# A change to a kernel

A Trainium2 kernel in raw Bass. Each change is traced through the code before it is run; then its result is given, and at the end why.

## The inputs

From the reference program:

~~~python
D_MODEL = 1024
BATCH = 1
SEQ = 256
DEPTH = 2
DEC_BATCH = 8
DEC_SEQ = 4
PAST_LEN = 256
PAGE_SIZE = 128
HEAD_DIM = 64
N_HEADS_A = D_MODEL // HEAD_DIM
MOBA_BLOCK = 256
MOBA_TOPK = 3
MOBA_QCHUNK = 128
DIL_GROUPS = ((128, 1), (512, 4), (2048, 16))
N_GROUPS_B = len(DIL_GROUPS)
N_HEADS_B = D_MODEL // (2 * HEAD_DIM)
W_MAX = max(w for w, _ in DIL_GROUPS)
ROT_DIM = HEAD_DIM // 4
ROPE_THETA = 500000.0
ATTN_SCALE = HEAD_DIM ** -0.5
D_FF = 2816
N_EXPERTS = 8
TOP_K = 2
D_FF_EXPERT = 3584
MOE_BLOCK = 128
N_A_LAYERS = DEPTH // 2
N_B_LAYERS = DEPTH - N_A_LAYERS
N_DENSE = (DEPTH + 1) // 2
N_MOE = DEPTH // 2
RMS_EPS = 1e-6
kernel_name = 'yoco_moba_dilated_moe_step'
~~~

The reference program's inputs, by name, type and shape:

~~~text
x_prompt: float32 [1, 256, 1024]
x_sample: float32 [8, 4, 1024]
cache_a_k: float32 [1, 20, 128, 16, 64]
cache_a_v: float32 [1, 20, 128, 16, 64]
cache_b_k: float32 [8, 256, 8, 64]
cache_b_v: float32 [8, 256, 8, 64]
page_table: int32 [8, 2]
norm_attn_a: float32 [1, 1024]
w_qkv_a: float32 [1, 1024, 3072]
qnorm_a: float32 [1, 64]
knorm_a: float32 [1, 64]
w_o_a: float32 [1, 1024, 1024]
norm_kv_b: float32 [1024]
w_kv_b: float32 [1024, 1024]
knorm_b: float32 [64]
norm_attn_b: float32 [1, 1024]
w_q_b: float32 [1, 1024, 1536]
qnorm_b: float32 [1, 64]
w_o_b: float32 [1, 512, 1024]
norm_ffn: float32 [2, 1024]
w_gu_dense: float32 [1, 1024, 5632]
w_down_dense: float32 [1, 2816, 1024]
w_router: float32 [1, 1024, 8]
w_gu_moe: float32 [1, 8, 1024, 7168]
w_down_moe: float32 [1, 8, 3584, 1024]
~~~

## The kernel

This version passes the check below. Parts that the changes do not touch are left out, as marked.

~~~python
import concourse.bass as bass
from concourse import mybir
from contextlib import ExitStack
F32 = mybir.dt.float32
F32R = mybir.dt.float32r
I32 = mybir.dt.int32
ALU = mybir.AluOpType
ACT = mybir.ActivationFunctionType
AXX = mybir.AxisListType.X
AXXY = mybir.AxisListType.XY
P = 128
D = 1024
KD = D // P
SEQ = 256
NSEQ, QLEN = 8, 4
NSAMP = NSEQ * QLEN
T = SEQ + NSAMP
PAST = 256
PAGE = 128
NPHYS = 20
DH = 64
HA, HB, GB = 16, 8, 3
# ... lines 23 to 30 left out
TB = [(0, P), (P, P), (2 * P, NSAMP)]
PIECE = 2048
RAW = 6
RING = 12
SPL = 3
QKV_P, WO_P, GU_P, DN_P, KV_P, QB_P, WOB_P = 12, 4, 22, 16, 4, 6, 2
PRE = QKV_P + WO_P + GU_P + DN_P + KV_P + QB_P + WOB_P
CAP, NG = 96, 3
HALF_W = (512, 384)
# ... lines 40 to 42 left out
PER = EXP_GU + EXP_DN
EXP_SIZE = [2048] * 16 + [1536] * 16 + [1024 * c for c in DN_CHUNKS]
EXP_AT = [sum(EXP_SIZE[:q]) for q in range(PER + 1)]
OVER = 5
CONST = {}
# ... lines 48 to 54 left out
NCONST = _at
# ... lines 56 to 69 left out
def build_program(nc, io):
    ctx = ExitStack()
    with ctx:
# ... lines 73 to 75 left out
        def sem(name):
            if name not in named:
                named[name] = ctx.enter_context(nc.semaphore(name))
            return named[name]
# ... lines 80 to 84 left out
        cst = sb("cst", [P, NCONST])
# ... lines 86 to 94 left out
        def con(name, rows=P):
# ... lines 96 to 142 left out
        KS, VS, RS = 4 * 4 * T, 4 * 1024, 4 * PIECE
        A = attention("a", HA, 1, MASK_A, dict(
# ... lines 145 to 147 left out
            vraw=[(False, 80000 + VS * i) for i in range(4)] + [(True, 4 * RS + VS * i) for i in range(4)]))
        B = attention("b", HB, GB, MASK_B, dict(
            q=0, k=13824, v=18432, pt=0, pvs=27648, p=49152, vT=62976, st=29696, qblk=78848, spt=85120, mask=86656, ps=4, units=UNITS_B,
            keys=[(True, 2 * RS + KS * i) for i in range(4)] + [(False, 30720 + KS * i) for i in range(4)],
            vraw=[(True, 2 * RS + 4 * KS + VS * i) for i in range(3)] + [(False, 67584 + VS * i) for i in range(2)]))
# ... lines 153 to 188 left out
        act = at("act", 36864, [P, NG, 32 * KE])
        pm4 = at("pm4", 47616, [P, 3, NG, P])
        pmt4 = at("pmt4", 52224, [P, NG, T])
        sg = at("sg", 58368, [P, NG, 512])
        xg = at("xg", 64512, [P, NG, 32 * KD])
        out_rows = at("out_rows", 70656, [P, NG, 256])
        htok = at("htok", 12288, [P, 3, D])
        mixed = [at("mixed0", 12288, [P, 3, D]), at("mixed1", 24576, [P, 3, D])]
        zeros = at("zeros", 92928, [P, NG, 256])
        am = at("am", 78848, [P, NG, 512])
        pm = at("pm", 86016, [P, 3, P])
        xgs = at("xgs", 89088, [P, D])
        out_toks = at("out_toks", 73728, [P, D])
        rw = sb("rw", [P, KD, NE])
# ... lines 203 to 209 stand in the diff
        gslot = at("gslot", 94944, [P, 3, NE])
        rowf = at("rowf", 93184, [P, 4, 3])
        rowi = at("rowi", 93312, [P, 4, 3], I32)
# ... lines 213 to 216 left out
        h_rows = nc.dram_tensor("h_rows", (NBLK + 1, CAP, D), F32, kind="Internal").ap()
        o_rows = nc.dram_tensor("o_rows", (NBLK + 1, CAP, D), F32, kind="Internal").ap()
        h_flat, o_flat = (x.rearrange("b s d -> (b s) d") for x in (h_rows, o_rows))
        def whole(rows, i):
            return rows[i].rearrange("s d -> (s d)").rearrange("(p n) -> p n", p=P)
        def block_rows(rows, n):
            return rows[bass.ds(n, 1)].rearrange("b s d -> (b s) d")
        T_E, T_H, T_N = 0, OVER + 1, 2 * OVER + 2
        pgt = sb("pgt", [1, 2 * NSEQ], I32)
        qs = sb("qs", [P, 2])
        psum = ctx.enter_context(nc.psum_tensor("psum", [P, 8, 512], F32))
        ps = [psum[:, i, :] for i in range(8)]
        def cols(w, lo, n):
            return w[:, lo:lo + n].rearrange("(k p) n -> p k n", p=P)
        W = []
        W += [cols(io["w_qkv_a"][0], 256 * i, 256) for i in range(QKV_P)]
        W += [cols(io["w_o_a"][0], 256 * i, 256) for i in range(WO_P)]
        for i in range(GU_P // 2):
            W += [cols(io["w_gu_dense"][0], o + 256 * i, 256) for o in (0, FF)]
        for i in range(DN_P):
            W += [cols(io["w_down_dense"][0][1408 * (i % 2):1408 * (i % 2 + 1), :], P * (i // 2), P)]
# ... lines 238 to 244 left out
        hi_ready, pieces_split, pieces_used = sem("hi_ready"), sem("pieces_split"), sem("pieces_used")
# ... lines 246 to 252 left out
        def split_hi(eng, p, size):
            eng.wait_ge(raw_loaded[p % RAW], 16 * (p // RAW + 1))
            if p >= SPL:
                eng.wait_ge(pieces_used, p - SPL + 1)
# ... lines 257 to 279 left out
        P_GU = P_WO + WO_P
# ... lines 281 to 285 left out
        tiles_b = (B["pieces"], 2, 38)
# ... lines 287 to 296 left out
        def gain(name, k):
            a, _ = CONST[name]
            return cst[:, a + k:a + k + 1]
# ... lines 300 to 306 stand in the diff
            loaded = sem(f"keys_loaded{z}")
            if n >= b["kring"]:
                eng.wait_ge(sem(f"scored_{tg}"), sample_scored(b, (n - b["kring"]) // 4))
            elif b["keys_after"][slot] is not None:
# ... lines 311 to 319 stand in the diff
            tg, nj = b["tag"], b["nj"]
            if z >= 1:
                eng.wait_ge(sem(f"scored_{tg}"), sample_scored(b, z - 1))
# ... lines 323 to 325 left out
        def query_block(eng, copy, b, gr):
            tg, nj, ng, groups = b["tag"], b["nj"], b["ng"], b["nj"] // 4
# ... lines 328 to 330 left out
            else:
                eng.wait_ge(sem(f"scored_{tg}"), sample_scored(b, groups - 1))
# ... lines 333 to 341 left out
        def _(eng):
            eng.dma_start(cst[:, G0:NCONST], io["const"][:, G0:NCONST]).then_inc(sem("gains_loaded"), 16)
            eng.dma_start(xT[:, 0:KD // 2, :], io["xT"][:, 0:KD // 2, :]).then_inc(sem("x_loaded"), 16)
            eng.dma_start(xT[:, KD // 2:KD, :], io["xT"][:, KD // 2:KD, :]).then_inc(sem("x_rest"), 16)
            eng.dma_start(cst[:, F0:F0 + P], io["const"][:, F0:F0 + P]).then_inc(sem("sum_loaded"), 16)
            for p in range(2):
                load_piece(eng, p, W[p])
            for lo, hi in ((0, F0), (F0 + P, G0)):
                eng.dma_start(cst[:, lo:hi], io["const"][:, lo:hi]).then_inc(sem("const_loaded"), 16)
            for p in range(2, RAW):
# ... lines 352 to 366 stand in the diff
            eng.wait_ge(sem("spv_done_a"), 2 * A["nj"])
            for p in range(P_WO + WO_P, PRE):
                load_piece(eng, p, W[p])
# ... lines 370 to 372 left out
            def expert_piece(e, q):
                lo, hi = P * EXP_AT[q], P * EXP_AT[q + 1]
                return io["w_moe"][bass.ds(e, 1), lo:hi].rearrange("e (p n) -> p e n", p=P)
            def expert_load(n, q, e):
                slot, size = q % RING, EXP_SIZE[q % PER]
                eng.dma_start(wexp[:, slot:slot + 1, 0:size], expert_piece(e, q % PER)).then_inc(exp_loaded[slot], 16)
# ... lines 379 to 381 left out
            for n in range(4):
                key_load(eng, B, n)
            eng.wait_ge(sem("normed_b"), B["nv"])
            for n in range(4, 2 * B["nj"]):
                key_load(eng, B, n)
            eng.wait_ge(sem("scored_b"), sample_scored(B, 0))
            eng.wait_ge(sem("spv_done_b"), 2 * B["nj"])
            for q in range(2, RING):
                if q < RAW:
                    eng.wait_ge(pieces_split, PRE - RAW + q + 1)
                else:
                    eng.wait_ge(pieces_used, PRE - SPL + (q - RAW) % SPL + 1 if q < RAW + SPL else PRE)
                expert_load(0, q, 0)
            def expert_loads(n, e, e_next, h_next, last=False):
                for q in range(RING, PER if last else PER + RING):
                    eng.wait_ge(pieces_used, PER * n + PRE + q - RING + 1)
                    expert_load(n, q, e if q < PER else e_next)
                    if q == RING + 2:
                        eng.wait_ge(sem("out_copied"), n + 1)
                        eng.dma_start(block_rows(o_rows, n), out_toks[0:CAP, :])\
# ... lines 402 to 408 stand in the diff
            for n in range(NE - 2):
                expert_loads(n, n, n + 1, n + 1)
            eng.wait_ge(sem("route_ready"), 3)
# ... lines 412 to 415 left out
            with eng.Else():
                with eng.Fori(0, OVER) as t:
                    e = entry(bass.ds(t + T_E, 1), NE - 1)
                    e_next = entry(bass.ds(t + T_E + 1, 1), NE - 1)
                    h_next = entry(bass.ds(t + T_H + 1, 1), NBLK - 1)
                    expert_loads(t + NE - 1, e, e_next, h_next)
                expert_loads(OVER + NE - 1, NE - 1, None, None, last=True)
            for i in range(6):
                c, half = i // 2, i % 2
                t0, w = TB[c]
                eng.wait_ge(sem("y_added"), i + 1)
                eng.dma_start(io["y"][t0:t0 + w, 512 * half:512 * half + 512], xtok[0:w, c, 512 * half:512 * half + 512])\
# ... lines 428 to 430 left out
        def _(eng):
            eng.dma_start(pgt[0:1, :], io["page_table"]).then_inc(sem("pages_loaded"), 16)
            eng.wait_ge(sem("x_loaded"), 16)
            for k in range(POOL_SQ):
                if k == KD // 2:
                    eng.wait_ge(sem("x_rest"), 16)
                nc.gpsimd.tensor_tensor(sq[:, k], xT[:, k], xT[:, k], ALU.mult).then_inc(sem("x_squared"), 1)
            eng.wait_ge(sem("pages_loaded"), 16)
            def cosine(b, r):
                eng.wait_ge(sem(f"gained_{b['tag']}"), r + 1)
                nc.gpsimd.tensor_tensor(b["dest"][r], b["gained"][r % 4], con("cos"), ALU.mult).then_inc(sem(f"waved_{b['tag']}"), 1)
            def sine(b, r):
                eng.wait_ge(sem(f"shuffled_{b['tag']}"), r + 1)
                nc.gpsimd.tensor_tensor(sq[:, 5 + r % 3], sq[:, 5 + r % 3], con("sin"), ALU.mult).then_inc(sem(f"waved_{b['tag']}"), 1)
            def store_keys(b, out):
                k0 = 8 if b is A else 0
                for half in range(2):
                    lo, hi = b["nj"] // 2 * half, b["nj"] // 2 * (half + 1)
                    eng.wait_ge(sem(f"finished_{b['tag']}"), k0 + hi)
                    eng.dma_start(out[P * lo:P * hi, :].rearrange("(j p) t -> p j t", p=P), b["kT"][:, lo:hi, :])\
# ... lines 451 to 453 left out
            def store_values(b, out):
                eng.wait_ge(sem(f"vtok_done_{b['tag']}"), b["nj"])
                eng.dma_start(out[0:SEQ, :].rearrange("(b p) n -> p b n", p=P), b["vtok"][:, 0:2, :]).then_inc(sem(f"v_stored_{b['tag']}"), 16)
                eng.dma_start(out[SEQ:T, :], b["vtok"][0:NSAMP, 2, :]).then_inc(sem(f"v_stored_{b['tag']}"), 16)
            def value_load(b, n):
                tg, slot = b["tag"], n % b["vring"]
                z, groups = n // 4, b["nj"] // 4
                seq, lo = 4 * (z // groups) + n % 4, 512 * (z % groups)
                loaded = sem(f"vraw_loaded{z}")
                if n >= b["vring"]:
                    eng.wait_ge(sem(f"spv_done_{tg}"), n - b["vring"] + 1)
                elif b["vraw_after"][slot] is not None:
# ... lines 466 to 480 stand in the diff
                value_load(A, n)
            store_keys(A, io["ak"])
            eng.wait_ge(sem("vtok_turned_a"), 4)
            clear_queries(A)
            for n in range(A["vring"], 2 * A["nj"]):
                value_load(A, n)
            store_values(A, io["av"])
# ... lines 488 to 495 left out
            eng.dma_start(rw[:, :, :], io["w_router"][0].rearrange("(k p) e -> p k e", p=P)).then_inc(sem("router_loaded"), 16)
# ... lines 497 to 507 left out
            eng.dma_start(B["mask"][:, :], io["mask_b"]).then_inc(sem("mask_loaded_b"), 16)
# ... lines 509 to 519 left out
            eng.wait_ge(pieces_split, B["pieces"] + (B["nrot"] + B["nv"]) // 2 + 2)
            new_keys(eng, nc.gpsimd.tensor_copy, B, 0)
            eng.wait_ge(sem("new_keys_b"), 1)
            eng.wait_ge(pieces_used, PRE - SPL + 1)
# ... lines 524 to 554 left out
            eng.wait_ge(sem("rows_ready"), 6)
            eng.wait_ge(sem("route_ready"), 2)
            for c in range(3):
                w = TB[c][1]
                for i in range(2):
                    nc.gpsimd.indirect_dma_start(h_flat, bass.IndirectOffsetOnAxis(ap=rowi[0:w, i, c:c + 1], axis=0),
                                                 htok[0:w, c, :], None).then_inc(sem("rows_moved"), 16)
            eng.wait_ge(sem("rows_moved"), 96)
            eng.wait_ge(sem("last_stored"), 16)
            for i in range(2):
                for c, (t0, w) in enumerate(TB):
                    nc.gpsimd.indirect_dma_start(mixed[i][0:w, c, :], None, o_flat,
                                                 bass.IndirectOffsetOnAxis(ap=rowi[0:w, 2 + i, c:c + 1], axis=0)).then_inc(sem("rows_moved"), 16)
            for b in "ab":
                eng.wait_ge(sem(f"k_stored_{b}"), 32)
                eng.wait_ge(sem(f"v_stored_{b}"), 32)
        @block.tensor
        def _(eng):
# ... lines 573 to 600 left out
            def project(b, tiles, sources):
                nrot, nt = b["nrot"], b["nrot"] + b["nv"]
# ... lines 603 to 658 left out
            def attend(b):
                tg, nj, ng = b["tag"], b["nj"], b["ng"]
                nt = b["nrot"] + b["nv"]
                out_bank = ps[b["s_bank"]]
                def bank_free(k, g):
                    u, ring = score_unit(b, k, g), len(b["score_banks"])
                    if u < ring:
                        bank = b["score_banks"][u]
                        if bank < 4:
                            eng.wait_ge(sem(f"normed_{tg}"), b["nv"] - 3 + (bank - nt) % 4)
# ... lines 669 to 732 left out
                def sample_values(k, z):
# ... lines 734 to 742 left out
                    for s in range(4):
                        n = 4 * z + s
                        slot = n % b["vring"]
# ... lines 746 to 786 left out
            def router(part):
                if part == 0:
                    eng.wait_ge(sem("router_scaled"), 1)
                eng.wait_ge(sem("added_wob"), 4 * part + 4)
# ... lines 791 to 794 left out
            def residual(p0, tiles, tag, b, early=False):
                kn, xh, xl, tg = b["nj"], b["ohi"], b["olo"], b["tag"]
                per, groups = tiles[1], kn // 4
                first = 4 * (groups - 1)
                for m in range(2) if early else range(KD):
# ... lines 800 to 806 left out
                    for k in range(first) if early else range(first if m < 2 else 0, kn):
                        if m == 0:
                            eng.wait_ge(sem(f"o_low_{tg}"), k + 1)
                            eng.wait_ge(sem(f"so_copied_{tg}"), groups + k // 4 + 1)
# ... lines 811 to 824 left out
            for k in range(KD):
                eng.wait_ge(sem("norm_lo_ready"), norm_count("norm_f", k))
                for t in range(4):
                    slot, c = (P_GU + t // 2) % SPL, (k * 2 + t % 2) * P
# ... lines 829 to 832 left out
            for i in range(1, GU_P // 2):
                for part in range(2):
# ... lines 835 to 840 left out
                    for s in range(2):
# ... lines 842 to 846 left out
                        ins.then_inc(tile_sem(tiles_gu, 4 * i + 2 * part + s), 1)
            for m in range(KD):
                for part in range(2):
# ... lines 850 to 862 left out
                    ins.then_inc(pieces_used, 1)
# ... lines 864 to 866 left out
            def turn_rows(i):
                half, c = i % 2, i // 2
                t0, w = TB[c]
                for u in range(4):
                    ins = nc.tensor.transpose(ps[ROW_BANK[i]][0:w, u * P:(u + 1) * P], xT[:, 4 * half + u, t0:t0 + w], con("ident"))
                ins.then_inc(sem("x_turned"), 1)
# ... lines 873 to 886 left out
            for c, (t0, w) in enumerate(TB):
                for d in range(c + 1):
                    wd = TB[d][1]
# ... lines 890 to 893 left out
            for d in range(3):
                wd = TB[d][1]
                ins = nc.tensor.matmul(ps[5][:, 0:8], con("ones", wd), sel[0:wd, 0, 8 * d:8 * d + 8], start=d == 0, stop=d == 2)
            ins.then_inc(sem("placed"), 1)
            def scatter():
                eng.wait_ge(sem("pmt_copied"), NG)
                eng.wait_ge(sem("last_copied"), 2)
                for c, (t0, w) in enumerate(TB):
                    if c == 2:
                        eng.wait_ge(sem("y_added"), 2)
                    for r in range(NG):
                        for j in range(4):
                            row = slice(32 * j, 32 * j + 32)
                            ins = nc.tensor.matmul(ps[j + 4 * (c % 2)][0:w, 0:256], pmt4[row, r, t0:t0 + w],
                                                   out_rows[row, r, :], start=r == 0, stop=r == NG - 1)
                    ins.then_inc(sem("scattered"), 1)
            def one_hot_turn(r):
                if r == 0:
                    eng.wait_ge(sem("one_hot"), 2)
                if r == 2:
                    eng.wait_ge(sem("pmt_copied"), 1)
# ... lines 915 to 943 stand in the diff
                for q in range(8, EXP_GU):
                    if q == 8:
                        eng.wait_ge(sem("x_rows"), 6)
                    if q == 16:
                        eng.wait_ge(sem("silu_done"), 6 * n + NG)
                    if q == 24:
                        eng.wait_ge(sem("gated_up"), 6 * n + NG)
                    gate_or_up(n, q)
# ... lines 952 to 958 left out
                for dq in range(EXP_DN):
                    q = EXP_GU + dq
                    take_expert(n, q)
                    if dq == 0:
                        eng.wait_ge(sem("act_ready"), 6 * n + NG)
                        eng.wait_ge(sem("out_copied"), n + 1)
                        if last:
                            eng.wait_ge(sem("pmt_copied"), NG)
                    for k in range(DN_CHUNKS[dq]):
                        if kk == 16:
                            eng.wait_ge(sem("act_ready"), 6 * n + 2 * NG)
                        for r in range(NG):
# ... lines 971 to 975 left out
                    ins.then_inc(pieces_used, 1)
            eng.wait_ge(sem("one_hot"), 1)
            eng.wait_ge(sem("rows_ready"), 6)
# ... lines 979 to 990 stand in the diff
                expert_begin(n + 1)
            eng.wait_ge(sem("route_ready"), 3)
            over = eng.value_load(tab[0:1, T_N:T_N + 1], min_val=0, max_val=OVER)
# ... lines 994 to 1003 left out
        def _(eng):
            eng.wait_ge(sem("gains_loaded"), 16)
            done = [0]
            def split_upto(p):
                while done[0] <= min(p, PRE - 1):
                    src = W[done[0]]
                    split_hi(eng, done[0], src.shape[1] * src.shape[2])
                    done[0] += 1
# ... lines 1012 to 1019 left out
            def project(b, tiles, gains):
                nrot, nt, tg = b["nrot"], b["nrot"] + b["nv"], b["tag"]
# ... lines 1022 to 1049 left out
            def attend(b):
# ... lines 1051 to 1064 left out
                        eng.wait_ge(sem(f"pt_turned_{tg}"), k - b["ps"] + 1)
# ... lines 1066 to 1087 left out
                def sample_high(z):
                    eng.wait_ge(sem("picked"), b["z0"] + z + 1)
                    t0, j0 = SEQ + 16 * (z // (nj // 4)), 4 * z % nj
# ... lines 1091 to 1186 left out
            split_upto(B["pieces"] + 2)
# ... lines 1188 to 1190 left out
            split_upto(PRE - 1)
# ... lines 1192 to 1198 left out
            def copy_row(i, scaled):
                half, c = i % 2, i // 2
                w = TB[c][1]
                rows = ps[ROW_BANK[i]][0:w, :]
                eng.wait_ge(sem("x_turned"), i + 1)
                if scaled:
                    nc.scalar.activation(htok[0:w, c, 512 * half:512 * half + 512], rows, ACT.Copy, scale=mst[0:w, c, 2:3]).then_inc(sem("rows_ready"), 1)
                else:
                    nc.scalar.activation(xtok[0:w, c, 512 * half:512 * half + 512], rows, ACT.Copy).then_inc(sem("x_rows"), 1)
            copy_row(0, False)
            copy_row(1, False)
            eng.wait_ge(sem("mst_ready"), 1)
            eng.wait_ge(sem("rows_summed"), 1)
            nc.scalar.activation(mst[:, 0:2, 1], ps[5][:, 0:2], ACT.Sqrt, bias=eps, scale=1.0 / D)
            nc.scalar.activation(mst[0:NSAMP, 2, 1:2], ps[5][0:NSAMP, 2:3], ACT.Sqrt, bias=con("eps", NSAMP), scale=1.0 / D).then_inc(sem("column_ready"), 1)
            eng.wait_ge(sem("row_factor"), 1)
            for i in range(6):
                copy_row(i, True)
            for i in range(2, 6):
                copy_row(i, False)
            def out_copy(i, tag):
                r0, nr = 2 * i, 2 - i
                nc.scalar.activation(out_rows[:, r0:r0 + nr, :].rearrange("p r d -> p (r d)"), ps[6 + i][:, 0:256 * nr], ACT.Copy)\
                    .then_inc(sem(tag), 1)
            def expert(n, last=False):
                def silu(half, r):
                    wd = HALF_W[half]
                    eng.wait_ge(pieces_used, PER * n + PRE + 16 * half + 8)
# ... lines 1227 to 1230 left out
                eng.wait_ge(pieces_used, PER * n + PRE)
                eng.wait_ge(sem("out_stored"), 16 * n + 16)
                for r in range(NG):
# ... lines 1234 to 1238 left out
                for r in range(NG):
                    silu(0, r)
                if last:
                    for r in range(NG):
                        eng.wait_ge(sem("one_hot_turned"), r + 1)
                        nc.scalar.activation(pmt4[:, r, :], ps[(6, 7, 6)[r]][:, 0:T], ACT.Copy).then_inc(sem("pmt_copied"), 1)
                for r in range(NG):
# ... lines 1246 to 1252 stand in the diff
            over = eng.value_load(tab[0:1, T_N:T_N + 1], min_val=0, max_val=OVER)
            def finish(last):
                expert(last, last=True)
                eng.wait_ge(pieces_used, PER * last + PER + PRE)
# ... lines 1257 to 1266 left out
        def _(eng):
# ... lines 1268 to 1270 left out
            def split_upto(p):
                while done[0] <= min(p, PRE - 1):
                    src = W[done[0]]
                    split_lo(eng, done[0], src.shape[1] * src.shape[2])
                    done[0] += 1
# ... lines 1276 to 1291 left out
            def project(b, tiles):
                nrot, nt, tg = b["nrot"], b["nrot"] + b["nv"], b["tag"]
                for m in range(nt + 3):
# ... lines 1295 to 1298 left out
                    if nrot <= m < nt:
                        eng.wait_ge(tile_sem(tiles, m), tile_count(tiles, m))
                        V.tensor_tensor(b["vT"][:, m - nrot], ps[m % 4][:, 0:T], b["rs"][:, 0], ALU.mult).then_inc(sem(f"normed_{tg}"), 1)
# ... lines 1302 to 1317 left out
                    if 0 <= m - 7 < nrot:
                        r = m - 7
                        eng.wait_ge(sem(f"spread_{tg}"), r + 1)
                        eng.wait_ge(sem(f"rotated_{tg}"), r + 1)
# ... lines 1322 to 1329 stand in the diff
                eng.wait_ge(sem(f"mask_loaded_{tg}"), 16)
                def masked_max(k, u):
                    st = b["st"][:, u % 4]
                    if ng > 1 and k >= b["ps"]:
                        eng.wait_ge(sem(f"pt_turned_{tg}"), k - b["ps"] + 1)
                    for g in range(ng):
                        eng.wait_ge(sem(f"scored_{tg}"), score_unit(b, k, g) + 1)
                        for i, (lo, hi) in enumerate(((0, P), (P, 384))):
                            at_ = ps[score_bank(b, k, g)][:, lo:hi]
                            out = at_ if ng == 1 else b["p"][:, k % b["ps"], g, lo:hi]
                            ins = V.tensor_tensor_reduce(out=out, in0=at_, in1=b["mask"][:, 384 * g + lo:384 * g + hi], scale=1.0,
# ... lines 1341 to 1344 left out
                def probabilities(k, u):
# ... lines 1346 to 1353 left out
                    V.tensor_scalar(p[:, 0, 0:P], p[:, 0, 0:P], st[:, 16:17], None, ALU.mult)
                    V.tensor_scalar(p[:, 0, P:384], p[:, 0, P:384], st[:, 17:18], None, ALU.mult).then_inc(sem(f"probs_{tg}"), 1)
# ... lines 1356 to 1366 left out
                            eng.wait_ge(sem(f"pt_turned_{tg}"), k - b["ps"] + 1)
# ... lines 1368 to 1379 left out
                def sample_low(z):
                    eng.wait_ge(sem("so_high"), b["z0"] + z + 1)
                    t0, j0 = SEQ + 16 * (z // groups), 4 * z % nj
# ... lines 1383 to 1405 left out
                if b is A:
                    query_block(eng, V.tensor_copy, b, 0)
                    eng.wait_ge(pieces_split, b["pieces"] + (b["nrot"] + b["nv"]) // 2 + 2)
                    new_keys(eng, V.tensor_copy, b, 0)
                for t in range(len(b["units"]) + 5):
# ... lines 1411 to 1424 left out
                    else:
# ... lines 1426 to 1429 left out
                        for k in now[1:2]:
                            max_job(k)
                        if low[0] == P_:
# ... lines 1433 to 1439 stand in the diff
            V.tensor_scalar(qs[:, 0:1], gain("qn_a", 0), SCALE, None, ALU.mult)
            V.tensor_scalar(qs[:, 1:2], gain("qn_b", 0), SCALE, None, ALU.mult).then_inc(sem("q_gains"), 1)
            eng.wait_ge(sem("x_loaded"), 16)
# ... lines 1443 to 1446 left out
            split_upto(1)
# ... lines 1448 to 1450 left out
            for m in range(KD):
                eng.wait_ge(tile_sem(tiles_wo, m), tile_count(tiles_wo, m))
                add_tile(m, "wo")
                if m % 2 == 0:
                    if m > 0:
                        norm_lo("norm_f", "g_ffn0", m - 1, hh, hl)
                    split_upto(P_WO + m // 2 + 2)
                    norm_lo("norm_f", "g_ffn0", m, hh, hl)
            norm_lo("norm_f", "g_ffn0", KD - 1, hh, hl)
            split_upto(P_GU + 2)
            norm_factor("norm_f", rs)
            for i in range(GU_P // 2 + 1):
                if i < GU_P // 2:
                    split_upto(P_GU + 2 * i + 2)
                    for s in range(2):
# ... lines 1466 to 1469 left out
                        V.tensor_tensor(gate_s[:, t % 4], ps[4 * ((i + 1) % 2) + s][:, 0:T], rs[:, 0], ALU.mult).then_inc(sem("gate_normed"), 1)
                    split_upto(P_GU + 2 * i + 3)
                    for s in range(2):
# ... lines 1473 to 1476 left out
                        V.tensor_tensor(gate_u[:, t % 4], ps[4 * ((i + 1) % 2) + 2 + s][:, 0:T], rs[:, 0], ALU.mult).then_inc(sem("up_normed"), 1)
                        eng.wait_ge(sem("silued"), t + 1)
                        eng.wait_ge(sem("up_normed"), t + 1)
                        V.tensor_tensor(gate_u[:, t % 4], gate_s[:, t % 4], gate_u[:, t % 4], ALU.mult).then_inc(sem("gated"), 1)
# ... lines 1481 to 1485 left out
            for m in range(KD):
                split_upto(P_DN + 2 * m + 3)
                eng.wait_ge(pieces_used, P_DN + 2 * m + 2)
# ... lines 1489 to 1498 left out
            V.tensor_tensor(rwg[:, :, 0:NE], rw[:, :, :], cst[:, g1:g1 + KD].unsqueeze(2).to_broadcast([P, KD, NE]), ALU.mult).then_inc(sem("router_scaled"), 1)
# ... lines 1500 to 1540 left out
            def one_hot_last():
                for c, (t0, w) in enumerate(TB):
                    for r in range(NG):
                        ins = V.tensor_scalar(pm4[0:w, c, r, :].rearrange("p (j s) -> p j s", j=4),
                                              con("slots", w)[:, 32 * r:32 * r + 32].unsqueeze(1).to_broadcast([w, 4, 32]),
                                              pslot[0:w, c, NE - 1:NE], None, ALU.is_equal)
                ins.then_inc(sem("one_hot"), 1)
            def add_mixed(j, c):
                w = TB[c][1]
                ins = V.scalar_tensor_tensor(out=xtok[0:w, c, :], in0=mixed[j][0:w, c, :], scalar=mst[0:w, c, 6 + j:7 + j], in1=xtok[0:w, c, :],
                                             op0=ALU.mult, op1=ALU.add)
                if c == 2:
                    chain(ins)
            def add_rows(i):
                c, half = i // 2, i % 2
                w = TB[c][1]
# ... lines 1557 to 1561 left out
                V.scalar_tensor_tensor(out=y, in0=src, scalar=gslot[0:w, c, NE - 1:NE], in1=y, op0=ALU.mult, op1=ALU.add)\
# ... lines 1563 to 1565 left out
            V.tensor_tensor(mst[:, :, 3], mst[:, :, 3], mst[:, :, 2], ALU.mult).then_inc(sem("mst_ready"), 1)
            ov = lambda i: ovf[:, i, :]
            ovb = CONST["over"][0]
            ov_e, ov_b = cst[:, ovb:ovb + 16], cst[:, ovb + 16:ovb + 32]
            cnt = ps[5][:, 0:8].unsqueeze(2).to_broadcast([P, NE, 2])
# ... lines 1571 to 1583 stand in the diff
            j0 = CONST["slots"][0]
            eng.wait_ge(sem("route_ready"), 1)
            chain(V.tensor_tensor_scan(ov(2), ov(1), ov(0), 0.0, ALU.mult, ALU.add))
            starts = ov(2).rearrange("p (e b) -> p e b", b=2)[:, :, 0]
            V.scalar_tensor_tensor(out=ovf[:, 3, 0:NE], in0=starts, scalar=float(CAP), in1=con("extra"), op0=ALU.mult, op1=ALU.add)
            V.tensor_tensor(s3(10), pslot[:, :, :], con("row0").rearrange("p (c e) -> p c e", e=NE), ALU.add)
            chain(V.tensor_scalar(s3(8), pslot[:, :, :], CAP + 0.5, None, ALU.is_gt))
            chain(V.tensor_tensor(s3(8), s3(8), ovf[:, 3, 0:NE].unsqueeze(1).to_broadcast([P, 3, NE]), ALU.mult))
            chain(V.tensor_tensor(s3(10), s3(10), s3(8), ALU.add))
            V.tensor_tensor(s3(8), s3(4), s3(10), ALU.mult)
            chain(V.tensor_tensor(s3(9), s3(5), s3(10), ALU.mult))
            V.tensor_reduce(rowf[:, 0, :], s3(8), AXX, ALU.add)
            chain(V.tensor_reduce(rowf[:, 1, :], s3(9), AXX, ALU.add))
            chain(V.tensor_scalar(rowf[:, 2:4, :], rowf[:, 0:2, :], float(CAP), None, ALU.add))
            V.tensor_copy(rowi.rearrange("p k c -> p (k c)"), rowf.rearrange("p k c -> p (k c)")).then_inc(sem("route_ready"), 1)
            chain(V.tensor_reduce(tabf[:, T_N:T_N + 1], ov(0), AXX, ALU.max))
            V.tensor_scalar(tabf[:, T_N:T_N + 1], tabf[:, T_N:T_N + 1], float(OVER), None, ALU.mult)
            chain(V.tensor_tensor(fours(0), four(ov(2)), cst[:, j0:j0 + OVER].unsqueeze(2).to_broadcast([P, OVER, 16]), ALU.is_equal))
            chain(V.tensor_tensor(fours(0), fours(0), four(ov(0)), ALU.mult))
            chain(V.tensor_reduce(ovf[:, 4, 0:OVER], fours(0), AXX, ALU.add))
            chain(V.tensor_tensor(fours(80), fours(0), four(ov_e), ALU.mult))
# ... lines 1605 to 1607 left out
            chain(V.scalar_tensor_tensor(out=ovf[:, 6, 0:OVER], in0=cst[:, j0:j0 + OVER], scalar=-(OVER + 1.0), in1=ovf[:, 4, 0:OVER],
                                         op0=ALU.add, op1=ALU.mult))
# ... lines 1610 to 1618 left out
            def expert(n, first=False, last=False):
                def turn(half, r):
                    wd, k0 = HALF_W[half], 16 * half
                    eng.wait_ge(sem("gated_up"), 6 * n + NG * half + r + 1)
                    V.transpose(act[:, r, 32 * k0:32 * k0 + wd], am[:, r, 0:wd]).then_inc(sem("act_ready"), 1)
                def gate_up(half, r):
                    wd = HALF_W[half]
                    eng.wait_ge(sem("silu_done"), 6 * n + NG * half + r + 1)
                    eng.wait_ge(pieces_used, PER * n + PRE + 16 * half + 16)
                    if half == 1 or not first:
                        eng.wait_ge(sem("act_ready"), 6 * n + NG * half)
                    V.tensor_tensor(am[:, r, 0:wd], sg[:, r, 0:wd], ps[NG + r][:, 0:wd], ALU.mult).then_inc(sem("gated_up"), 1)
                if last:
                    one_hot_last()
                for half in range(2):
                    if half == 1 and last:
                        eng.wait_ge(sem("rows_moved"), 192)
                        eng.wait_ge(sem("x_rows"), 6)
# ... lines 1637 to 1639 left out
                    for r in range(NG):
                        gate_up(half, r)
                    for r in range(NG):
                        turn(half, r)
                if not last:
                    eng.wait_ge(pieces_used, PER * n + PRE + EXP_GU)
                    eng.wait_ge(sem("xg_loaded"), 16 * n + 16)
# ... lines 1647 to 1656 stand in the diff
            over = eng.value_load(tab[0:1, T_N:T_N + 1], min_val=0, max_val=OVER)
            before_last = steps[0]
            with eng.If(over == 0):
# ... lines 1660 to 1669 left out
def constants():
    import numpy as np
    c = np.zeros((P, NCONST), np.float32)
    def put(name, a):
        lo, hi = CONST[name]
        c[:, lo:hi] = a
# ... lines 1676 to 1704 left out
def masks():
# ... lines 1706 to 1722 left out
    for g, (win, dil) in enumerate(((128, 1), (512, 4), (2048, 16))):
        ok = lambda q, k: (k <= q) & (q - k <= win) & ((q - k) % dil == 0)
        mb[:, 384 * g:384 * (g + 1)] = prompt(ok)
        for gr in range(2):
            lo = 384 * GB + T * (GB * gr + g)
            mb[:, lo:lo + T] = np.concatenate(sample(ok, gr), axis=1)
    return tuple(np.where(m, 0.0, NEG).astype(np.float32) for m in (ma, mb))
# ... lines 1730 to 1740 left out
def kernel(x_prompt, x_sample, cache_a_k, cache_a_v, cache_b_k, cache_b_v, page_table,
# ... lines 1742 to 1750 left out
    for name, v in (("g_attn_a", norm_attn_a), ("g_ffn0", norm_ffn[0]), ("g_kv", norm_kv_b), ("g_attn_b", norm_attn_b),
                    ("g_ffn1", norm_ffn[1])):
        lo, hi = CONST[name]
        const[:, lo:hi] = np.asarray(v).reshape(KD, P).T
    lo, hi = CONST["g_slots"]
    const[:, lo:hi] = np.asarray(norm_ffn[1]).reshape(4, KD, 32).transpose(0, 2, 1).reshape(P, KD)
    for name, v in (("qn_a", qnorm_a), ("kn_a", knorm_a), ("qn_b", qnorm_b), ("kn_b", knorm_b)):
        lo, hi = CONST[name]
        const[:, lo] = np.tile(np.asarray(v).reshape(DH), 2)
    mask_a, mask_b = masks()
    arrays = dict(
        xT=np.ascontiguousarray(x.reshape(T, KD, P).transpose(2, 1, 0)), const=const, mask_a=mask_a, mask_b=mask_b,
        cache_a_k=np.asarray(cache_a_k).reshape(NPHYS, 4, 32, 2, 4, P).transpose(3, 0, 5, 1, 4, 2).reshape(2, NPHYS, P, 4 * PAGE), cache_a_v=np.asarray(cache_a_v).reshape(1, NPHYS, PAGE, HA * DH),
# ... lines 1764 to 1768 left out
    io = {k[3:]: nc.dram_tensor(k, v.shape, mybir.dt.from_np(v.dtype), kind="ExternalInput").ap() for k, v in arrays.items()}
    for name, shape in (("y", (T, D)), ("ak", (HA * DH, T)), ("av", (T, HA * DH)), ("bk", (HB * DH, T)), ("bv", (T, HB * DH))):
        io[name] = nc.dram_tensor(f"out_{name}", shape, F32, kind="ExternalOutput").ap()
# ... lines 1772 to 1780 left out
~~~

## The check

Each version is built for the chip and then run in the instruction-level simulator with its race detector on. The run must end, and the outputs must be finite and agree with the reference within bounds. A version can fail by a data race, a semaphore race, a deadlock, NaN or inf, wrong values, a read of memory that it has not written, or a refusal by the build. The simulator fills memory that was never written with NaN and refuses most reads of bytes that still belong to an earlier tile. The race detector takes semaphore waits and drains, with what follows from them, as order. Queue order serves between TensorE's matmuls and transposes, except in the row-tile case below; on another engine it does not order a compute instruction's write after an earlier compute instruction's read, whatever the distance. It also counts as data races, when nothing orders them, two engines on one PSUM bank and 32-partition quadrant, reads included; two matmuls from different row tiles of one tiling mode into one bank and quadrant; and two Pool instructions in which different Q7 cores both read or both write the same 16 partitions, the cores being counted from each operand's start partition. A wait on an engine's compute instruction covers its earlier compute instructions. Most reads of SBUF or PSUM bytes last written under another tensor's name are refused, padding included.

## Change 1, to the kernel above

~~~diff
--- before.py
+++ after.py
@@ -203,7 +203,7 @@
         rwg = at("rwg", 96256, [P, KD, 32])
         ovw = at("ovw", 96256, [P, 256])
         lg = rt[:, 1, :]
-        FIRST_BANKS = (7, 5)
+        FIRST_BANKS = (7, 5, 6)
         ROW_BANK = (0, 1, 2, 3, 4, 6)
         sel = at("sel", 93696, [P, 12, 3 * NE])
         pslot = at("pslot", 94848, [P, 3, NE])
@@ -300,7 +300,9 @@
         def last_piece(b, i):
             end = b["pieces"] + (b["nrot"] + b["nv"]) // 2 + 2
             return max(p for p in range(end) if p % RAW == i)
-        def key_load(eng, b, n):
+        def page_number(eng, i):
+            return eng.value_load(pgt[0:1, i:i + 1], min_val=0, max_val=NPHYS - 1)
+        def key_load(eng, b, n, pages=None):
             tg, slot = b["tag"], n % b["kring"]
             z, groups = n // 4, b["nj"] // 4
             seq, lo = 4 * (z // groups) + n % 4, 512 * (z % groups)
@@ -311,9 +313,8 @@
                 eng.wait_ge(pieces_split, last_piece(b, b["keys_after"][slot]) + 1)
             if b is A:
                 for j in range(2):
-                    pg = eng.value_load(pgt[0:1, 2 * seq + j:2 * seq + j + 1], min_val=0, max_val=NPHYS - 1)
                     eng.dma_start(b["keys"][slot][:, 4 * j:4 * j + 4].rearrange("p b c n -> p (b c n)"),
-                                  io["cache_a_k"][z % groups][bass.ds(pg, 1)].rearrange("a p n -> p (a n)")).then_inc(loaded, 16)
+                                  io["cache_a_k"][z % groups][bass.ds(pages[2 * seq + j], 1)].rearrange("a p n -> p (a n)")).then_inc(loaded, 16)
             else:
                 eng.dma_start(b["keys"][slot][:, 0:8].rearrange("p b c n -> p (b c n)"), io["cache_b_k"][seq]).then_inc(loaded, 32)
         def new_keys(eng, copy, b, z):
@@ -352,15 +353,16 @@
                 load_piece(eng, p, W[p])
             eng.dma_start(A["mask"][:, :], io["mask_a"]).then_inc(sem("mask_loaded_a"), 16)
             eng.wait_ge(sem("pages_loaded"), 16)
+            pages = [page_number(eng, i) for i in range(2 * NSEQ)]
             for n in range(2):
-                key_load(eng, A, n)
+                key_load(eng, A, n, pages)
             for p in range(RAW, P_WO + 2):
                 load_piece(eng, p, W[p])
             for n in range(2, 8):
-                key_load(eng, A, n)
+                key_load(eng, A, n, pages)
             eng.wait_ge(sem("normed_a"), A["nv"])
             for n in range(8, 2 * A["nj"]):
-                key_load(eng, A, n)
+                key_load(eng, A, n, pages)
             eng.wait_ge(sem("scored_a"), sample_scored(A, A["nj"] // 2 - 1))
             for p in range(P_WO + 2, P_WO + WO_P):
                 load_piece(eng, p, W[p])
@@ -402,7 +404,7 @@
                             .then_inc(sem("last_stored" if last else "out_stored"), 16)
                     if q == 20 and not last:
                         eng.wait_ge(sem("rows_moved"), 96)
-                        eng.wait_ge(sem("xg_ready"), 2 * n + 2)
+                        eng.wait_ge(sem("xg_ready"), NG * (n + 1))
                         eng.dma_start(xgs[:, :], h_flat[bass.ds(h_next * CAP, P), :]).then_inc(sem("xg_loaded"), 16)
             def entry(at, most):
                 return eng.value_load(tab[0:1, at], min_val=0, max_val=most)
@@ -466,15 +468,16 @@
                     eng.wait_ge(pieces_split, last_piece(b, b["vraw_after"][slot]) + 1)
                 if b is A:
                     for j in range(2):
-                        pg = eng.value_load(pgt[0:1, 2 * seq + j:2 * seq + j + 1], min_val=0, max_val=NPHYS - 1)
-                        eng.dma_start(b["vraw"][slot][:, j, :], io["cache_a_v"][0][bass.ds(pg, 1), :, lo:lo + 512]
+                        eng.dma_start(b["vraw"][slot][:, j, :], io["cache_a_v"][0][bass.ds(pages[2 * seq + j], 1), :, lo:lo + 512]
                                       .rearrange("a p n -> p (a n)")).then_inc(loaded, 16)
                 else:
                     eng.dma_start(b["vraw"][slot], io["cache_b_v"][seq].rearrange("(j p) n -> p j n", p=P)).then_inc(loaded, 32)
             eng.wait_ge(sem("const_loaded"), 32)
+            pages = []
             for r in range(A["nrot"]):
                 cosine(A, r)
                 sine(A, r)
+                pages.append(page_number(eng, r))
                 if 8 <= r < 12:
                     value_load(A, r - 8)
             for n in range(4, A["vring"]):
@@ -915,29 +918,27 @@
                 for c, (t0, w) in enumerate(TB):
                     ins = nc.tensor.transpose(ps[(6, 7, 6)[r]][:, t0:t0 + w], pm4[0:w, c, r, :], con("ident", w)[:, 0:w])
                 ins.then_inc(sem("one_hot_turned"), 1)
-            def gather(part):
-                for k in range(4):
-                    out = ps[FIRST_BANKS[part]][:, 0:4 * CAP].rearrange("p (r k s) -> p k r s", r=NG, k=4)[:, k]
-                    for c, (t0, w) in enumerate(TB):
-                        for j in range(4):
-                            lo = 256 * j + 32 * (4 * part + k)
-                            ins = nc.tensor.matmul(out[32 * j:32 * j + 32], htok[0:w, c, lo:lo + 32],
-                                                   pm[0:w, c, 0:CAP].rearrange("p (r s) -> p r s", r=NG), start=c == 0, stop=c == 2)
+            def gather(r):
+                for c, (t0, w) in enumerate(TB):
+                    for j in range(4):
+                        ins = nc.tensor.matmul(ps[FIRST_BANKS[r]][32 * j:32 * j + 32, 0:256], pm[0:w, c, 32 * r:32 * r + 32],
+                                               htok[0:w, c, 256 * j:256 * j + 256], start=c == 0, stop=c == 2)
                 ins.then_inc(sem("rows_gathered"), 1)
             def take_expert(n, q):
                 before = PRE // RAW if q % RING < RAW else 0
                 eng.wait_ge(exp_loaded[q % RING], 16 * (PER // RING) * n + 16 * (before + q // RING + 1))
-            def gate_or_up(n, q):
+            def gate_or_up(n, q, groups=range(NG)):
                 half, part, k = q // 16, q // 8 % 2, q % 8
                 wd = HALF_W[half]
                 take_expert(n, q)
-                for r in range(NG):
+                for r in groups:
                     for j in range(4):
                         ins = nc.tensor.matmul(ps[NG * part + r][32 * j:32 * j + 32, 0:wd], xg[:, r, 32 * k:32 * k + 32],
                                                wexp[:, q % RING, wd * j:wd * j + wd], start=k == 0, stop=k == KD - 1)
-                ins.then_inc(pieces_used, 1)
+                if NG - 1 in groups:
+                    ins.then_inc(pieces_used, 1)
             def expert_begin(n):
-                eng.wait_ge(sem("xg_ready"), 2 * n + 2)
+                eng.wait_ge(sem("xg_ready"), NG * (n + 1))
                 for q in range(8):
                     gate_or_up(n, q)
             def expert(n, last=False):
@@ -979,12 +980,16 @@
             gather(0)
             eng.wait_ge(sem("route_ready"), 1)
             gather(1)
-            eng.wait_ge(sem("x_rows"), 3)
-            eng.wait_ge(sem("xg_ready"), 1)
-            for q in range(4):
-                gate_or_up(0, q)
-            eng.wait_ge(sem("xg_ready"), 2)
-            for q in range(4, 8):
+            eng.wait_ge(sem("x_rows"), 6)
+            gather(2)
+            for r in range(2):
+                eng.wait_ge(sem("xg_ready"), r + 1)
+                for q in range(2):
+                    gate_or_up(0, q, (r,))
+            eng.wait_ge(sem("xg_ready"), NG)
+            for q in range(2):
+                gate_or_up(0, q, (2,))
+            for q in range(2, 8):
                 gate_or_up(0, q)
             for n in range(NE - 1):
                 expert(n)
@@ -1246,7 +1251,7 @@
                     silu(1, r)
             eng.wait_ge(sem("mst_ready"), 2)
             nc.scalar.activation(mst[:, :, 4], mst[:, :, 3], ACT.Exp).then_inc(sem("column_ready"), 1)
-            eng.wait_ge(sem("xg_ready"), 2)
+            eng.wait_ge(sem("xg_ready"), NG)
             for n in range(NE - 1):
                 expert(n)
             eng.wait_ge(sem("route_ready"), 3)
@@ -1322,8 +1327,10 @@
                         V.tensor_tensor(b["dest"][r], b["dest"][r], ps[(5, 7)[r % 2]][:, 0:T], ALU.mult).then_inc(sem(f"finished_{tg}"), 1)
                     if m == 3:
                         head_floor("norm_" + tg, b["rs"])
-                    if m < nt and m % 2 == 0:
+                    if m < nt and m % 2 == 0 and (b is A or m < nt - 2):
                         split_upto(b["pieces"] + m // 2 + 2)
+                    if b is B and m == nt - 3:
+                        split_upto(b["pieces"] + nt // 2 + 1)
             def attend(b):
                 tg, nj, ng = b["tag"], b["nj"], b["ng"]
                 groups = nj // 4
@@ -1433,7 +1440,8 @@
                             prompt_low(low[1])
                         if kind4 == S_:
                             sample_low(i4)
-                eng.wait_ge(sem(f"v_stored_{tg}"), 32)
+                if b is A:
+                    eng.wait_ge(sem("v_stored_a"), 32)
             def add_tile(m, tag):
                 V.tensor_tensor(xT[:, m], xT[:, m], ps[m % 4][:, 0:T], ALU.add).then_inc(sem(f"added_{tag}"), 1)
                 eng.wait_ge(sem(f"added_{tag}"), m + 1)
@@ -1571,13 +1579,14 @@
             eng.wait_ge(sem("placed"), 2)
             V.tensor_tensor(ov(0).rearrange("p (e b) -> p e b", b=2), cnt, ov_b.rearrange("p (e b) -> p e b", b=2), ALU.is_gt).then_inc(sem("route_ready"), 1)
             gs = CONST["g_slots"][0]
-            def gains(k0, nk):
-                return cst[:, gs + k0:gs + k0 + nk].unsqueeze(1).unsqueeze(3).to_broadcast([P, NG, nk, 32])
-            for part in range(2):
-                eng.wait_ge(sem("rows_gathered"), part + 1)
-                V.tensor_tensor(xg[:, :, 128 * part:128 * part + 128].rearrange("p r (k s) -> p r k s", k=4),
-                                ps[FIRST_BANKS[part]][:, 0:4 * CAP].rearrange("p (r k s) -> p r k s", r=NG, k=4), gains(4 * part, 4), ALU.mult)\
-                    .then_inc(sem("xg_ready"), 1)
+            def times_gains(r):
+                rows = xg[:, r, :].rearrange("p (k s) -> p k s", k=KD)
+                V.tensor_tensor(rows, rows, cst[:, gs:gs + KD].unsqueeze(2).to_broadcast([P, KD, 32]), ALU.mult).then_inc(sem("xg_ready"), 1)
+            for r in range(NG):
+                eng.wait_ge(sem("rows_gathered"), r + 1)
+                V.transpose(xg[:, r, :], ps[FIRST_BANKS[r]][:, 0:256]).then_inc(sem("xg_turned"), 1)
+                eng.wait_ge(sem("xg_turned"), r + 1)
+                times_gains(r)
             def fours(lo):
                 return ovw[:, lo:lo + 16 * OVER].rearrange("p (j x) -> p j x", j=OVER)
             four = lambda a: a.unsqueeze(1).to_broadcast([P, OVER, 16])
@@ -1647,10 +1656,10 @@
                     for r in range(NG):
                         for j in range(4):
                             ins = V.transpose(xg[32 * j:32 * j + 32, r, :], xgs[32 * r:32 * r + 32, 256 * j:256 * j + 256])
-                    ins.then_inc(sem("xg_ready"), 1)
-                    eng.wait_ge(sem("xg_ready"), 2 * n + 3)
-                    rows = xg[:, :, :].rearrange("p r (k s) -> p r k s", k=KD)
-                    V.tensor_tensor(rows, rows, gains(0, KD), ALU.mult).then_inc(sem("xg_ready"), 1)
+                        ins.then_inc(sem("xg_turned"), 1)
+                    for r in range(NG):
+                        eng.wait_ge(sem("xg_turned"), NG * n + NG + r + 1)
+                        times_gains(r)
             for n in range(NE - 1):
                 expert(n, first=n == 0)
             eng.wait_ge(sem("route_ready"), 3)
~~~

### Trace

1. The diff, in order.
- `FIRST_BANKS` gains bank 6.
- `page_number` is added; `key_load` takes `pages`, and SP reads 16 page numbers once.
- SP's wait before the `xgs` load becomes `NG * (n + 1)`.
- Pool fills its own `pages`, one per rotation tile, for `value_load`.
- `gather(r)` swaps operands: `pm` stationary, `htok` moving, 256 columns into banks 7, 5, 6.
- `gate_or_up` takes `groups`; `expert_begin` waits for `NG * (n + 1)`.
- PE's first expert starts by row group; `x_rows` 6 replaces 3.
- ACT waits `xg_ready` for NG.
- V splits B's last piece at m = nt - 3.
- V's wait on `v_stored_b` goes; `v_stored_a` stays.
- V transposes out of PSUM into `xg`, then applies gains in place, with new semaphore `xg_turned`; later experts follow that pattern.

2. Page lists. `PRE` and the tile widths give A 12 pieces, so 24 tiles: 8 are v and `nrot` is 16. Pool's loop makes 16 entries, as does `range(2 * NSEQ)` on SP. Is an entry used before it exists? At r = 8 Pool holds entries 0 to 8, and `value_load(A, 0)` uses 0 and 1. At r = 11, n = 3 uses 6 and 7, with 12 held. The later loads run after all 16. Both engines wait for `pages_loaded` 16 before reading `pgt`. The number of reads falls from 32 to 16 per engine, though 16 values now live together; register capacity is not printed. No index is missing.

3. Gather layout. The old bank held, at partition 32j+d and column (r,k,s), feature 256j+32k+d of slot 32r+s. The new product gives partition 32j+s and column 32k+d the element `h[slot 32r+s, 256j+32k+d]`. Then `V.transpose(xg[:, r, :], ps[...][:, 0:256])` works in 32×32 blocks, as the Trainium skill states for VectorE, so `xg[32j+d, r, 32k+s]` receives that element. That is what the matmul slices `xg[:, r, 32*k:32*k+32]` need. The gain `g_slots` at row 32j+d, column k is feature 256j+32k+d; `times_gains` broadcasts over s. Values agree.

4. Legality. Output [32, 256] fp32 is 1024 bytes, inside one 2 KiB bank. The contraction is w rows on both operands. The four j outputs start at partitions 0, 32, 64, 96. The accumulation over c finishes for each j with `start` at c = 0, in its own quadrant, so interleaving the j groups clears no other group's bits. VectorE may read PSUM fp32, by the PSUM page of the Trainium skill, and the destination is SBUF. The partition starts are all 0. The c = 2 contraction has 32 rows, the same K sequence as the old `gather`, into each bank and quadrant.

5. Banks. Can bank 6 still be read as a row bank? `ROW_BANK[5]` is 6, and ACT reads it twice, last in `copy_row(5, False)`. That makes `x_rows` equal 2 + 4 = 6, and `gather(2)` waits for 6. Bank 5 holds the counts, read by V before `route_ready` 1, for which `gather(1)` waits. `gather(0)` follows `rows_ready` 6 in bank 7. The early gate tiles use banks 0 to 2, after the same `x_rows` 6. Up tiles use banks 3 to 5, after `xg_ready` NG, so V's read of bank 5 is over. The down phase's reuse of 6 and 7 is behind that wait too. ACT's six reads need `x_turned`, `mst_ready`, `rows_summed` and `row_factor`, all produced earlier, so no cycle is formed.

6. The first expert by hand. r = 0 waits `xg_ready` 1 and runs q = 0, 1; r = 1 waits 2; then NG, r = 2 with q = 0, 1. Does `pieces_used` count twice? `if NG - 1 in groups` is false for (0,) and (1,), true for (2,), so q = 0 and 1 add two and q = 2 to 7 add six: eight, as before. `start` fires at q = 0 in each r's bank, and q = 1 to 7 accumulate there. SP refills slot 0 only after `PRE + 1`, hence after all three groups.

7. Counts over experts. V makes `xg_turned` 1, 2, 3, each waited before the gain. Expert n's waits are `NG * n + NG + r + 1`: n = 0 gives 4, 5, 6; n = 6 gives 22, 23, 24, and each expert increments three times, once per r. `xg_ready` is 3 before expert 0, 6 after it; `expert_begin(1)` waits for 6. SP's wait before expert n's reload is 3(n+1): the previous transposes of `xgs` precede those gain steps. No weaker count remains: ACT's `xg_ready` wait is NG too. The overwriting transposes stay behind `pieces_used ... + EXP_GU`.

8. Same-engine order on V. The transpose writes `xg[:, r, :]`, the wait on `xg_turned` precedes the in-place multiply, and the Trainium skill's warning that VectorE's flush is no fence is thereby met. Transposes and multiplies of different r touch disjoint 1024-byte ranges.

9. B's split. B has 10 pieces, `nt` = 20, `nrot` = 16. Even m through 16 reaches pieces+10; m = 17 now reaches pieces+11, which is PRE-1, formerly reached at m = 18. Does it need a use that PE cannot reach? With SPL = 3 it needs piece pieces+8 used, that is tiles 16 and 17. V at m = 17 has already waited on tile 17's semaphore. ACT's high split of that piece is in left-out lines, so whether it needs V's m = 18 work cannot be seen; nothing printed makes a cycle. The split total is unchanged for Pool and the key loads.

10. The removed wait. `v_stored_b` covered the DMA reads of B's `vtok`. The likely extent is from v = 18432, 3×512×4 = 6144 bytes, ending at 24576. `htok` spans 12288 to 24576 and is written by ACT after the residual. Does anything else order the write? The printed Pool wait on `v_stored_b` is at the kernel end, too late. B's `kT` at 13824 lies under the same `htok`, and its stores also count on a semaphore, `k_stored_b`. The removed line did not name that; in the passing version a guard for the key stores likely stands in left-out lines. Whether it also covers the value stores is not printed; ACT has left-out lines directly before `copy_row`, and Pool has thirty before its row scatter. This one stays open.

11. Weighing. Layout, banks, counts and same-engine ordering close on printed lines. The riskiest new access is `gather(2)` into bank 6, closed by `eng.wait_ge(sem("x_rows"), 6)`. The residual risk is a data race of `htok` against the value stores, resting on unseen lines; a hang from the earlier split is less likely. The forecast is that the version passes.

Verdict before the run: it passes the check (chance of passing: 73 in 100).

### Result

The version failed with a data race.

~~~text
RaceCondition: Single-core race (core 0)
WRITE(htok_114) without proper synchronization with prior op READ(vtok_b_90) that updates v_stored_b to 16, but this WRITE only waited on v_stored_b >= 0. The prior op is SDMA packets on SWDGE queue 0 (qPoolDynamic) engines 0,1,2,3,4,5,6,7,8,9,10,11,12,13,14,15 (#68 on engine 0).
Prior Instruction I-2662 :  PL DMACopy wait:S[vtok_done_b]>=4 out=[dt.float32@out_bv_set:[[512, 128], [65536, 2], [1, 512]]] in=[dt.float32@vtok_b_90_set:[[1536, 128], [512, 2], [1, 512]]] queue=qPoolDynamic mode=Copy oob_is_err=True cce_op=AluOpType.bypass single_packet=False ant_dge_precooked=False  update:S[v_stored_b]+=16
Current Instruction I-15690 : ACT Activation wait:S[x_turned]>=4 out=[dt.float32@htok_114_set+1536:[[3072, 128], [1, 512]]] in=[dt.float32@psum_set+1536:[[4096, 128], [1, 512]], 0, dt.float32@mst_129_set+10:[[24, 128], [1, 1]], 0] func=ActivationFunctionType.Copy  update:S[rows_ready]++1
~~~

## Trying a fix

Step 10 found this fault: the removed V wait on `v_stored_b`. I-2662 reads `vtok_b_90`; ACT's I-15690 overwrites it at `htok_114_set+1536`, byte 12288 + 6144 = 18432, B's `v`. Its `copy_row(3, True)` needs 32; ACT, the overwriting engine, can wait, leaving V free.

~~~diff
--- before.py
+++ after.py
@@ -1218,4 +1218,5 @@
             nc.scalar.activation(mst[0:NSAMP, 2, 1:2], ps[5][0:NSAMP, 2:3], ACT.Sqrt, bias=con("eps", NSAMP), scale=1.0 / D).then_inc(sem("column_ready"), 1)
             eng.wait_ge(sem("row_factor"), 1)
+            eng.wait_ge(sem("v_stored_b"), 32)
             for i in range(6):
                 copy_row(i, True)
~~~

Both value stores add 16, so ACT's 32 counts every read of `vtok` before any `htok` write. The later `mixed[0]` writes follow through `rows_ready` 6. No cycle is expected: in the passing version V waited for the same stores before the residual that `x_turned` needs. The risk left is another access that leaned on V's old wait, or a fault in the new first-expert path that this race hid. Passing is likely. Chance of passing: 85 in 100.

The patched version passed the check.

The run confirms that ACT's wait removes the race; the patched version was not run on a chip. It cures the fault and keeps V's wait on `v_stored_b` out. The wait stands before all six scaled copies, though those for i = 0 to 2 end at byte 18432, so their overlap with the stores is given up.

"counts every read of `vtok`" is too wide: 32 counts the two stores' reads. That V's old wait preceded "the residual" guesses at left-out lines.

## Why change 1 failed

The deciding rule, from the DMA engines page of the Trainium skill, is that a DMA's full completion count is the order a kernel author has. Before the change V waited at the end of `attend` for both B value stores, and that wait protected the `htok` write; the chain from it, likely through the residual adds whose results PE turns and ACT copies, lies partly in left-out lines. After the change a chip has no such order either, and a late store could send `htok` rows to `out_bv`; not run.

The trace in hindsight. Step 10 reached the right place and step 11 turned away from it. Step 10 asked "Does anything else order the write?", found the printed Pool wait "too late", and left the point open, since whether a key-store guard "also covers the value stores" was not printed. The forecast of a pass then rested on such a cover, with nothing on the page for it.

The printed code weighs the other way. Key and value stores count on separate semaphores, `k_stored_b` and `v_stored_b`. The removed line was the only printed wait on the latter before ACT's copies, and A's was kept.

The inference about the key stores fits the result: the copies for i = 0 to 2 cover 12288 to 18432, overlap `kT` from 13824, and were not reported. A guard for keys need not cover the values, and here it did not. Step 11 then called this a "residual risk" and named `gather(2)` into bank 6 the riskiest new access, although that access had a printed wait and the `htok` write had lost V's. Step 10 also miscounts, harmlessly: the Pool lines left out before the row scatter, 524 to 554, are 31, not thirty.

To carry over. When a change removes a wait on a DMA store's semaphore, find who next writes the stored bytes, by address under any tensor's name, and, where that is an engine, require that the store's full count is waited for, directly, through a chain or by a drain that waits for it, before that write. A wait for a sibling store's full count stands in for it where that store follows, with an increment, in every ring that the first one uses.
